# A change to a kernel

A Trainium2 kernel in raw Bass. Each change is traced through the code before it is run; then its result is given, and at the end why.

## The inputs

From the reference program:

~~~python
D_MODEL = 1024
BATCH = 1
SEQ = 1024
DEPTH = 1
MIX_WIDTH = D_MODEL
HEAD_DIM = 64
ATTN_WIDTH = MIX_WIDTH // 2
N_Q_HEADS = ATTN_WIDTH // HEAD_DIM
N_KV_HEADS = 2
KV_WIDTH = N_KV_HEADS * HEAD_DIM
TOK_WIDTH = MIX_WIDTH - ATTN_WIDTH
N_TOK_HEADS = TOK_WIDTH // HEAD_DIM
N_IN = ATTN_WIDTH + 2 * KV_WIDTH + 2 * TOK_WIDTH
CHUNK = 128
Q_BLOCK = 128
GRID_W = 64
ROPE_THETA = 10000.0
D_FF = 2816
CONV_W = 3
N_MOD = 6
EPS = 1e-6
SSM_D_INNER = D_MODEL
SSM_HEAD_DIM = 64
SSM_HEADS = SSM_D_INNER // SSM_HEAD_DIM
SSM_GROUPS = 4
SSM_STATE = 128
SSM_CONV = 4
SSM_CHUNK = 128
SSM_CONV_DIM = SSM_D_INNER + 2 * SSM_GROUPS * SSM_STATE
ATT_D = D_MODEL
ATT_HEAD_DIM = 64
ATT_HEADS = ATT_D // ATT_HEAD_DIM
ATT_BLOCK = 128
RMS_EPS = 1e-6
IN_SPLITS = (SSM_D_INNER, SSM_CONV_DIM, SSM_HEADS, ATT_D, ATT_D, ATT_D, ATT_HEADS, ATT_D, D_MODEL, D_MODEL)
IN_COLS = SSM_D_INNER + SSM_CONV_DIM + SSM_HEADS + 4 * ATT_D + ATT_HEADS + 2 * D_MODEL
_drawn_inputs = setup_inputs
def setup_inputs(seed=0):
    out = dict(first_inputs(seed))
    for name, value in second_inputs(seed + 1).items():
        if name != "x":
            out[name + "_2"] = value
    return out
def setup_inputs(seed=0):
    import zlib
    import numpy as np
    out = dict(_drawn_inputs(seed))
    spreads = {}
    factors = {'b_ada': 2.739,
     'g_norm1': 3.273,
     'g_q': 8.0,
     'g_k': 8.0,
     'g_tok_v': 6.277,
     'b_s': 8.0,
     'g_attn_out': 3.711,
     'g_tok_out': 4.104,
     'g_norm2': 3.174,
     'b_conv': 8.0,
     'conv_b_2': 2.815}
    for name, (base, spread) in spreads.items():
        noise = np.random.default_rng([zlib.crc32(name.encode()), seed]).standard_normal(out[name].shape)
        drawn = base * np.exp(spread * noise) if base else spread * noise
        out[name] = __import__('jax').numpy.asarray(drawn.astype(out[name].dtype))
    for name, factor in factors.items():
        out[name] = (out[name] * factor).astype(out[name].dtype)
    return out
~~~

## The kernel

This version passes the check below. Parts that the changes do not touch are left out, as marked.

~~~python
from contextlib import ExitStack
import numpy as np
import concourse.bass as bass
from concourse import mybir
F32 = mybir.dt.float32
F32R = mybir.dt.float32r
ACT = mybir.ActivationFunctionType
ALU = mybir.AluOpType
AX = mybir.AxisListType.X
T = 1024
KT = 8
NFF = 22
# ... lines 13 to 15 left out
HALF = (slice(0, 512), slice(512, 1024))
# ... lines 17 to 59 left out
GATE_PAIRS = [(("gs", 4), ("gs", 5)), (("gs", 6), ("gs", 7)), (("za", 0), ("za", 1)),
              (("za", 2), ("za", 3)), (("za", 4), ("za", 5)), (("ga", 0), ("ga", 1)),
              (("ga", 2), ("ga", 3)), (("ga", 4), ("ga", 5)), (("za", 6), ("ga", 6))]
def apart():
    return [("w",) + key for pair in UP_PAIRS + GATE_PAIRS for key in pair]
def places(order):
    seen = {}
    return [seen.setdefault((k, twice(n), j) if k == "w" else (k, n, j), len(seen))
            for k, n, j in order]
def twice(name):
    if name == "again":
        return "out"
    return name[:4] if name.startswith(("down", "out2")) else name
# ... lines 73 to 78 stand in the diff
        kb = 1024
        def at(name, cols, dt, off):
            return nc.alloc_sbuf_tensor_at(name, [128, cols], dt, offset=base + off)
        self.hl = at("hl", 3 * 2048, F32R, 0)
# ... lines 83 to 117 left out
        self.tiles = [i for i, s in enumerate(self.plan) if s[0] == "w"]
# ... lines 119 to 123 left out
        self.value = {}
        self.known = {}
    def sem(self, name):
        if name not in self.sems:
# ... lines 128 to 133 stand in the diff
    def wrr(self, i, n=1):
        return self.wr[:, i * 1024:(i + n) * 1024]
    def p(self, name, j=0, n=1):
        o = POFF[name] + j
        return self.par[:, o:o + n]
    def hth(self, k):
        return self.ht[:, k * 1024:(k + 1) * 1024]
    def htl(self, k):
        return self.ht[:, (8 + k) * 1024:(9 + k) * 1024]
# ... lines 143 to 147 left out
        if key not in self.sm_of:
# ... lines 149 to 154 left out
class Seven:
    def __init__(self, K, name, x, last, pairs, sums, sixth, mixed, highs, fourth=None):
        self.K, self.name, self.x, self.pairs = K, name, x, pairs
# ... lines 158 to 206 left out
        K, t = self.K, {1: 2, 2: 3, 3: 1, 5: 4}.get(k)
# ... lines 208 to 215 left out
    def value(self, t, m):
# ... lines 217 to 240 left out
class Engine:
    def __init__(self, K, name, op):
        self.K, self.name, self.op = K, name, op
# ... lines 244 to 246 left out
        self.key = None
# ... lines 248 to 251 left out
    def wait_ge(self, sem, n):
        if sem is not None and self.reached.get(sem.name, 0) < n:
            self.reached[sem.name] = n
            self.op.wait_ge(sem, n)
    def counts(self, sem_name, by, label):
        K = self.K
        K.value[sem_name] = K.value.get(sem_name, 0) + by
        if label:
            K.known[label] = K.sem(sem_name), K.value[sem_name]
        return K.sem(sem_name), by
    def done(self, *label):
        return self.counts(self.name + "_done", 1, label)
    def lands(self, sem_name, *label):
        return self.counts(sem_name, 16, label)
    def previous(self, sem_name):
        return self.K.sem(sem_name), self.K.value.get(sem_name, 0)
    def mark(self, *label):
        n = self.name + "_done"
        self.K.known[label] = self.K.sem(n), self.K.value.get(n, 0)
# ... lines 271 to 306 left out
    def fetch(self, key, count=2):
        if self.key != key:
            i = self.K.tiles[self.next_tile]
            assert self.K.plan[i][1:] == key, (self.K.plan[i], key)
            self.ahead(i, count)
            self.next_tile += 1
            self.key, self.block_of_key = key, i
        return self.slot_of[self.block_of_key]
# ... lines 315 to 332 left out
def pt2(K, u):
    r = K.wrr(12 + 4 * u, 4)
# ... lines 335 to 345 left out
    return (4, 8, 12, 17) if ORDER[p] >= 10 else (2,)
def after_fillers(e, gen):
    while e.fillers:
        e.fill(1)
# ... lines 350 to 360 stand in the diff
        yield
class TensorEngine(Engine):
    def __init__(self, K, op):
        super().__init__(K, "pe", op)
        self.emptied = [()] * 8
    def bank_free(self, b):
        for label in self.emptied[b]:
            self.wait_ge(*self.K.at(*label))
    def empties(self, pair, *labels):
        self.emptied[2 * pair] = self.emptied[2 * pair + 1] = labels
# ... lines 371 to 373 left out
        K, a = self.K, self.K.htf[:, i * 1024:(i + 1) * 1024]
# ... lines 375 to 385 left out
        K, row = self.K, self.K.w(ROWS[m])
# ... lines 387 to 392 left out
    def dense(self, key, pair, x, kt=KT, n0=0, nk=None, halves=(0, 1), bank=None, at=None,
              name=None):
        K = self.K
        if at is None:
            at = self.fetch(key), self.block_of_key, self.next_tile - 1
        s, i, tile = at
        nk = nk or kt
        for h in halves:
            b = 2 * pair + (h if bank is None else bank)
            out = K.bank(b)
            c = HALF[h]
            for j in range(kt):
                w0 = s * 2048 + n0 + j * (1024 // nk)
                wh = K.hl[:, w0:w0 + 128]
                wl = K.hl[:, w0 + 1024:w0 + 1152]
                xh, xl, ready = x(j, h)
                if j == 0:
                    self.bank_free(b)
                    self.wait_ge(*K.at("whi", i))
                    self.wait_ge(*K.at("wlo", i))
                for label in ready:
                    self.wait_ge(*K.at(*label))
                self.op.matmul(out, wh, xh[:, c], start=(j == 0), stop=False)
                self.op.matmul(out, wh, xl[:, c], start=False, stop=False)
                t = self.op.matmul(out, wl, xh[:, c], start=False, stop=(j == kt - 1))
                if j < kt - 1:
                    yield
            t.then_inc(*self.done("full", *(name or key), h))
            self.mark("used", tile)
            yield
    def two(self, key_a, pair_a, key_b, pair_b, x, first=KT):
        at_a = self.fetch(key_a, 1), self.block_of_key, self.next_tile - 1
        at_b = self.fetch(key_b, 1), self.block_of_key, self.next_tile - 1
        gens = [self.dense(key, pair, x, halves=(h,), at=at)
                for h in (0, 1) for key, pair, at in ((key_a, pair_a, at_a),
                                                      (key_b, pair_b, at_b))]
        for a, b in (gens[0:2], gens[2:4]):
            for _ in zip(a, b):
                pass
    def run(self, gen):
        for _ in gen:
            pass
    def fill(self, n):
        while n > 0 and self.fillers:
            try:
                next(self.fillers[0])
                n -= 1
            except StopIteration:
                self.fillers.pop(0)
    def flush(self):
        while self.fillers:
            self.fill(1)
    def hidden(self, name):
        K = self.K
        return lambda j, h: (K.hth(j), K.htl(j), (("hi", name, j, h), ("lo", name, j, h)))
    def sums(self, tiles, after, ncol, pair, key, bank=0):
        K = self.K
        rhs = K.c_one[:, 0:1] if ncol == 1 else K.cst[:, 256:384:64]
        self.consts()
        for label in after:
# ... lines 453 to 462 left out
        K = self.K
# ... lines 464 to 473 left out
        K = self.K
# ... lines 475 to 495 left out
        K = self.K
# ... lines 497 to 569 left out
    def scores(self, A, g, h, qt, q, kh, kl, causal, ready):
        K = self.K
        nk = (qt + 1) * 128 if causal else 1024
        pair = g % 2
        qs = K.wrr(q)[:, qt * 128:(qt + 1) * 128]
        for half in range((nk + 511) // 512):
            c = slice(half * 512, min(nk, half * 512 + 512))
            out = K.ps[pair][:, c]
            diag = causal and c.stop == nk
            self.bank_free(2 * pair + half)
            for label in ready:
                self.wait_ge(*K.at(*label))
            self.op.matmul(out, qs, K.wrr(kh)[:, c], start=True, stop=False)
            t = self.op.matmul(out, qs, K.wrr(kl)[:, c], start=False, stop=not diag)
            if diag:
                self.consts()
                self.wait_ge(*K.at("maskr"))
                t = self.op.matmul(K.ps[pair][:, nk - 128:nk], K.idr[:, :], K.maskr[:, :],
                                   start=False, stop=True)
        t.then_inc(*self.done("scores", A, g))
        free = (("top", A, g),) if causal else (("top", A, g), ("exp", A, g))
        for half in range((nk + 511) // 512):
            self.emptied[2 * pair + half] = free
    def turn(self, A, g, qt, p, causal):
        K = self.K
# ... lines 595 to 608 left out
    def back(self, A, g, qt, hi, lo, v, causal, ready):
        K = self.K
        nk = qt + 1 if causal else 8
        for gg in (g - 1, g):
            for half in range((((qt if gg == g else qt - 1) + 1 if causal else 8) + 3) // 4):
                self.wait_ge(*K.at("phi", A, gg, half))
                self.wait_ge(*K.at("plo", A, gg, half))
        for label in ready:
            self.wait_ge(*K.at(*label))
        self.bank_free(6)
        for j in range(nk):
            c0 = 128 if causal and j == qt else 0
            for n, m in enumerate((hi, lo)):
                t = self.op.matmul(K.ps[3][:, c0:256], K.wrr(v)[:, j * 128:(j + 1) * 128],
                                   m[:, j, c0:256], start=(j == 0 and n == 0),
                                   stop=(j == nk - 1 and n == 1))
        t.then_inc(*self.done("product", A, g // 2))
        self.emptied[6] = (("out", A, g // 2),)
    def attend1(self):
        K = self.K
# ... lines 629 to 635 stand in the diff
            if s == 62:
                self.spread(23, 0, "tok", ())
            if 0 <= s < 64:
                self.turn(1, s, s % 8, 18 + s % 4, False)
# ... lines 640 to 646 left out
        self.empties(0, ("toknorm", 7))
    def mix_out1(self):
        K = self.K
        def x(j, h):
            return K.hth(j), K.htl(j), (("hi", "mix", j, h), ("lo", "mix", j, h))
        self.sums([8], [("attsq", 3)], 1, 2, "att")
        at_a = self.fetch(("out", 0), 1), self.block_of_key, self.next_tile - 1
        at_b = self.fetch(("out", 1), 1), self.block_of_key, self.next_tile - 1
# ... lines 655 to 679 left out
        K = self.K
# ... lines 681 to 689 left out
        K = self.K
# ... lines 691 to 697 left out
    def ffn(self):
        K = self.K
        x = self.hidden("ffn")
        for f in range(NFF):
            if f == 0:
                at_a = self.fetch(("up", 0), 1), self.block_of_key, self.next_tile - 1
                at_b = self.fetch(("up", NFF), 1), self.block_of_key, self.next_tile - 1
# ... lines 705 to 724 left out
        K = self.K
# ... lines 726 to 742 left out
        K = self.K
# ... lines 744 to 756 left out
        K = self.K
# ... lines 758 to 766 left out
        K = self.K
# ... lines 768 to 823 left out
        at = {}
        for key, pair in ((("dtf", 0), 2), (("gs", 0), 0), (("gs", 1), 1)):
# ... lines 826 to 839 left out
        K = self.K
# ... lines 841 to 861 left out
    def ssm(self):
        K = self.K
# ... lines 864 to 883 left out
        for g in range(4):
# ... lines 885 to 925 left out
            for pr in (0, 1):
# ... lines 927 to 938 left out
                for c in range(8):
                    cc = slice(c * 128, (c + 1) * 128)
                    self.bank_free(6 + c // 4)
                    for hh in (0, 1):
                        o = (2 * pr + hh) * 64
                        a = slice(64 * hh, 64 * hh + 64)
                        t = self.op.matmul(K.ps[3][a, cc], K.xdt[:, c, o:o + 64],
                                           w(DT[2 * pr + hh])[:, cc], start=True, stop=True)
                    if c % 4 == 3:
                        t.then_inc(*self.done("ydiag", g, pr, c // 4))
                self.empties(3, ("ysum", g, pr))
                self.fill(8)
            side = norm(g)
# ... lines 952 to 958 stand in the diff
        def raw_rows(name, p, label):
# ... lines 960 to 965 stand in the diff
                self.emptied[7] = (("zasilu", p, h),)
                yield
                yield
        def gate(p):
            for h in (0, 1):
                yield from self.dense(("ga", p), 3, x, halves=(h,), bank=1)
# ... lines 972 to 975 left out
        self.run(late)
        for n, _ in enumerate(self.dense(("v", 0), 3, x)):
            if n in (0, 9):
                next(self.side)
        self.empties(3, ("vraw", 0, 0), ("vraw", 0, 1))
        for n, _ in enumerate(self.dense(("q", 0), 1, x)):
            if n in (4, 6):
                next(self.side)
        self.empties(1, ("qraw", 0, 0), ("qraw", 0, 1))
        for p in range(8):
            self.run(late)
            self.to_tokens(8, [("vraw", p, 0), ("vraw", p, 1)], 2, ("v2", p))
            self.empties(2, ("vstack2", p))
            if p < 7:
                self.fillers = [raw_rows("v", p + 1, "vraw"), raw_rows("q", p + 1, "qraw")]
                late = after_fillers(self, self.keys(p + 1))
            else:
                self.fillers = [gate(p), silu_z(p)]
                late = None
            self.fill(8)
            def sc(s):
# ... lines 997 to 1007 stand in the diff
                if 0 <= s < 16:
                    self.turn(2, 16 * p + s, s % 8, 9 + (16 * p + s) % 3, True)
                if s >= 2 and s % 2 == 0:
                    g = 16 * p + s - 1
                    hi, lo, _ = pt2(K, (g // 2) % 2)
                    self.back(2, g, (s - 1) % 8, hi, lo, 6 + (s - 1) // 8, True,
# ... lines 1014 to 1028 stand in the diff
            self.empties(n % 2, ("m1", n))
        for n in range(8):
            pair = 2 + n % 2
            self.run(self.dense(("ba", n), pair, ya))
            self.empties(pair, ("gated", n))
        for h in (0, 1):
            for n in range(8):
                pair = n % 4
                self.run(self.dense(("out2_%d" % h, n), pair, merged, halves=(h,)))
# ... lines 1038 to 1045 left out
        K = self.K
# ... lines 1047 to 1058 left out
        K = self.K
# ... lines 1060 to 1079 left out
class ScalarEngine(Engine):
# ... lines 1081 to 1085 left out
    def part_weight(self, i, u):
        K = self.K
# ... lines 1088 to 1094 left out
        self.op.activation(K.hl[:, u * 2048:u * 2048 + 1024],
                           K.raw[:, i % 3 * 1024:(i % 3 + 1) * 1024],
                           ACT.Copy).then_inc(*self.done("whi", i))
    def modulation(self, i, m, n):
        K = self.K
        if n == 1:
            self.wait_ge(*K.at("row", m))
            self.op.activation(K.w(ROWS[m])[0:1, 0:256], K.bank(2 * (1 - m))[0:1, 0:256],
                               ACT.Copy).then_inc(*self.done("row_copy", m))
    def run(self, gen):
        for _ in gen:
            pass
    def fill(self, n):
        while n > 0 and self.fillers:
            try:
                next(self.fillers[0])
                n -= 1
            except StopIteration:
                self.fillers.pop(0)
    def flush(self):
        while self.fillers:
            self.fill(1)
    def full(self, *key):
        self.wait_ge(*self.K.at("full", *key, 0))
        self.wait_ge(*self.K.at("full", *key, 1))
    def sqrt(self, pair, ncol, scale, eps, key, bank=0):
        K = self.K
# ... lines 1122 to 1124 left out
        self.op.activation(r, K.ps[pair][:, 512 * bank:512 * bank + 8 * ncol], ACT.Sqrt, bias=eps,
                           scale=scale).then_inc(*self.done("sqrt", key))
    def high(self, src, hi, h, *label):
        c = HALF[h]
        self.op.activation(hi[:, c], src[:, c], ACT.Copy).then_inc(*self.done("hi", *label))
    def sum_high(self, st, t, *after):
        K = self.K
        for label in after:
            self.wait_ge(*K.at(*label))
        for m in (0, 1):
# ... lines 1135 to 1138 left out
            self.op.activation(st.high(t, m), st.value(t, m),
                               ACT.Copy).then_inc(*self.done("thi", st.name, t, m))
    def weights_high(self, st, i, *ks):
        K = self.K
        for k in ks if i < st.n else ():
# ... lines 1144 to 1148 left out
            self.op.activation(st.parts(k)[0], st.source(i, k),
                               ACT.Copy).then_inc(*self.done("uhi", st.name, i, k))
    def first_product(self, st, i):
        K = self.K
# ... lines 1153 to 1155 left out
        self.op.activation(st.mixed(0), K.bank(st.bank(i, 0)),
                           ACT.Copy).then_inc(*self.done("first", st.name, i))
    def start(self):
        K = self.K
        self.wait_ge(*K.at("const"))
        self.op.activation(K.csilu, K.p("c", 0, 8), ACT.Silu).then_inc(*self.done("csilu"))
        self.op.activation(K.idr[:, :], K.c_id, ACT.Copy).then_inc(*self.done())
        self.op.activation(K.maskr[:, :], K.c_mask, ACT.Copy, scale=-NEG,
                           bias=NEG).then_inc(*self.done("maskr"))
    def norm1(self):
        K, w = self.K, self.K.w
# ... lines 1167 to 1183 left out
        self.ahead(K.tiles[0] - 1)
        for n in range(16):
# ... lines 1186 to 1189 left out
            self.op.activation(K.hth(j)[:, c], w(YT[j])[:, c], ACT.Identity, bias=K.mod(0, j),
                               scale=1.0).then_inc(*self.done("hi", "norm1", j, h))
    def turned_c(self, t, u):
        self.wait_ge(*self.K.at("crow", u))
        self.op.activation(self.K.w(t), self.K.w(t), ACT.Silu).then_inc(*self.done("crow_silu", u))
    def stack_high(self, src, tiles, key, scale=1.0, twice=False):
        K = self.K
# ... lines 1197 to 1205 stand in the diff
        for hh in (0, 1):
            s = slice(64 * hh, 64 * hh + 64)
            self.op.activation(v3(K.wrr(tiles[hh]))[:, :, 0:64], ps[:, :, s],
                               ACT.Copy).then_inc(*self.done("vhi", key))
    def project1(self):
        K, w = self.K, self.K.w
        self.attention = self.attend1()
        def qk_tail(p, n):
            y, s = w(18 + 2 * (p % 2)), w(19 + 2 * (p % 2))
            self.full("in", n)
            self.wait_ge(*K.at("lo", "norm1", 7, 1))
            if n >= 2:
                self.wait_ge(*K.at("rot", n - 2))
                self.wait_ge(*K.at("stacklo", "q", n - 2))
            self.op.activation(s, K.ps[p % 2][:, :], ACT.Square).then_inc(*self.done("square", n))
            self.op.activation(y, K.ps[p % 2][:, :], ACT.Copy,
                               scale=K.p("gq") if n < 4 else
# ... lines 1223 to 1232 left out
        def v_tail(p, n):
            self.full("in", n)
            self.wait_ge(*K.at("stacklo", "q", 3))
            self.op.activation(w(18 + 2 * (p % 2)), K.ps[p % 2][:, :],
                               ACT.Copy).then_inc(*self.done("vcopy"))
# ... lines 1238 to 1241 left out
        def z_tail(p, m):
            y, s = w(18 + 2 * (p % 2)), w(19 + 2 * (p % 2))
            self.full("in", 10 + m)
            if m == 0:
                self.wait_ge(*K.at("stacklo", "q", 4))
# ... lines 1247 to 1262 left out
            self.op.activation(y, K.ps[3][:, :], ACT.Copy).then_inc(*self.done("ztokens", m))
# ... lines 1264 to 1296 left out
        K = self.K
# ... lines 1298 to 1314 left out
    def turn(self, A, g, qt, hi, causal):
        K = self.K
        nk = qt + 1 if causal else 8
        par = g % 2 if nk <= 4 else 0
        for half in range((nk + 3) // 4):
            bk = (half + par) % 2
            js = range(4 * half, min(nk, 4 * half + 4))
            src = v3(K.ps[2][:, bk * 512:bk * 512 + len(js) * 128])
# ... lines 1323 to 1329 left out
        K = self.K
# ... lines 1331 to 1336 left out
        K, w = self.K, self.K.w
# ... lines 1338 to 1372 left out
        K, w = self.K, self.K.w
# ... lines 1374 to 1405 left out
        K, w, c = self.K, self.K.w, HALF[h]
# ... lines 1407 to 1416 left out
    def ffn_factor(self, h):
        K = self.K
        r = K.small(("ffn", h), 4)
        self.wait_ge(*K.at("sums", "ffn", h))
        self.op.activation(r, K.bank(4 + h)[:, 0:4], ACT.Sqrt, bias=K.eps,
                           scale=1.0 / 1024).then_inc(*self.done("sqrt", "ffn", h))
    def ffn_high(self, j, h):
        K, c = self.K, HALF[h]
        self.wait_ge(*K.at("full", *out_key(h, 7), h))
        self.wait_ge(*K.at("y", "ffn", 8 * h + j))
        self.op.activation(K.hth(j)[:, c], K.w(j)[:, c], ACT.Identity, bias=K.mod(3, j),
                           scale=1.0).then_inc(*self.done("hi", "ffn", j, h))
    def ffn(self):
        K, w = self.K, self.K.w
# ... lines 1431 to 1433 left out
        def bias(n):
# ... lines 1435 to 1448 left out
            self.op.activation(w(i), K.ps[pair][:, :], ACT.Identity, bias=K.p("bc", n),
                               scale=K.p("wc", 44 + n)).then_inc(*self.done("bias", n))
# ... lines 1451 to 1492 left out
        K = self.K
# ... lines 1494 to 1499 left out
        K, w = self.K, self.K.w
# ... lines 1501 to 1509 left out
    def norm_half(self, h):
        K, w = self.K, self.K.w
# ... lines 1512 to 1514 left out
        self.op.activation(ra, K.bank(6)[:, 0:4], ACT.Sqrt, bias=K.eps,
                           scale=1.0 / 1024).then_inc(*self.done("sqrt", "xa", h))
        self.wait_ge(*K.at("ratio2", h))
        self.op.activation(q, q, ACT.Sqrt, bias=K.eps,
                           scale=1.0 / 1024).then_inc(*self.done("sqrt", "xq", h))
# ... lines 1520 to 1523 left out
        K = self.K
# ... lines 1525 to 1550 left out
        for key in (("dtf", 0), ("gs", 0), ("gs", 1)):
            self.fetch(key, 1)
    def gates(self):
        K, w = self.K, self.K.w
        st = K.gate
        def rates():
            Y, A, E = (w(i) for i in (16, 17, 18))
            r = slice(0, 64)
            self.full("dtf", 0)
            self.op.activation(Y[r, :], K.ps[2][r, :], ACT.Identity, bias=K.p("rowb")[r, :],
                               scale=1.0).then_inc(*self.done("rates"))
# ... lines 1562 to 1568 left out
            self.op.activation(E[r, :], E[r, :], ACT.Ln, bias=K.onev[r, :],
                               scale=1.0).then_inc(*self.done("log1p"))
        def tanh(j):
# ... lines 1572 to 1574 left out
            self.op.activation(w(21 + j % 2), K.ps[(0, 1, 3, 0)[j]][:, :], ACT.Tanh,
                               scale=0.5).then_inc(*self.done("gtanh", j))
        def gated(i, t):
# ... lines 1578 to 1583 left out
            self.op.activation(w(21 if t else 22), K.ps[0 if t else 1][:, :], ACT.Tanh,
                               scale=0.5).then_inc(*self.done("gated", i, t))
# ... lines 1586 to 1620 left out
    def ssm(self):
        K, w = self.K, self.K.w
        def conv_bias(n, pair, i, key):
# ... lines 1624 to 1633 left out
            self.op.activation(w(i), K.ps[pair][:, :], ACT.Identity, bias=K.p("bc2", n),
                               scale=K.p("wc2", 48 + n)).then_inc(*self.done("xbias", n))
# ... lines 1636 to 1641 left out
        def zs(j, pair, i):
# ... lines 1643 to 1647 left out
            self.op.activation(w(i), K.ps[pair][:, :], ACT.Tanh,
                               scale=0.5).then_inc(*self.done("ztanh", j))
# ... lines 1650 to 1718 left out
    def attend2(self):
        K, w = self.K, self.K.w
# ... lines 1721 to 1745 left out
        def silu_z(p):
            x = w(23)
            self.fetch(("za", p))
            for h in (0, 1):
# ... lines 1750 to 1752 left out
                self.op.activation(x[:, HALF[h]], K.ps[3][:, 512:1024], ACT.Tanh,
                                   scale=0.5).then_inc(*self.done("zatanh", p, h))
# ... lines 1755 to 1757 left out
        def gate(p):
            self.fetch(("ga", p))
            for h in (0, 1):
# ... lines 1761 to 1763 left out
                self.op.activation(w(8)[:, HALF[h]], K.ps[3][:, 512:1024], ACT.Tanh,
                                   scale=0.5).then_inc(*self.done("gatanh", p, h))
# ... lines 1766 to 1821 left out
    def last(self):
        K, w = self.K, self.K.w
# ... lines 1824 to 1838 left out
        for h in (0, 1):
            c = HALF[h]
            for n in range(8):
# ... lines 1842 to 1852 left out
                self.op.activation(w(n)[:, c], bank, ACT.Copy,
                                   scale=K.p("gpost", n)).then_inc(*self.done("o", h, n))
# ... lines 1855 to 1860 left out
    def final_factor(self, h):
        K = self.K
        r = K.small(("final", h), 4)
        self.wait_ge(*K.at("sums", "final", h))
        self.op.activation(r, K.bank(0)[:, 0:4], ACT.Sqrt, bias=K.eps,
                           scale=1.0 / 1024).then_inc(*self.done("sqrt", "final", h))
    def final_copy(self, h):
        K = self.K
# ... lines 1869 to 1884 left out
class VectorEngine(Engine):
# ... lines 1886 to 1888 left out
        K = self.K
# ... lines 1890 to 1894 left out
    def turned_modulation(self, i, m, j):
        K = self.K
        if i < EARLY:
            src = K.htf[:, i * 1024:(i + 1) * 1024]
# ... lines 1899 to 1916 left out
    def run(self, gen):
        for _ in gen:
            pass
    def fill(self, n):
        while n > 0 and self.fillers:
            try:
                next(self.fillers[0])
                n -= 1
            except StopIteration:
                self.fillers.pop(0)
    def flush(self):
        while self.fillers:
            self.fill(1)
# ... lines 1930 to 1933 left out
        K = self.K
# ... lines 1935 to 1938 left out
        K = self.K
# ... lines 1940 to 1951 left out
        K = self.K
# ... lines 1953 to 1959 left out
        K = self.K
        self.wait_ge(*K.at("prod", st.name, i, k))
        self.wait_ge(*K.at(made, st.name, i))
        for label in free:
# ... lines 1964 to 1966 left out
    def stack_low(self, src, hi, lo, key, scale=1.0, twice=False):
        K = self.K
        for hh in (0, 1):
# ... lines 1970 to 1979 left out
        K = self.K
        ps = v3(K.ps[pair][:, :])
        self.wait_ge(*K.at("vhi", key))
        for hh in (0, 1):
# ... lines 1984 to 1989 left out
        K, w = self.K, self.K.w
# ... lines 1991 to 2040 left out
        K, w = self.K, self.K.w
# ... lines 2042 to 2120 left out
        K = self.K
# ... lines 2122 to 2139 left out
        K = self.K
# ... lines 2141 to 2146 left out
        K = self.K
# ... lines 2148 to 2161 left out
        K = self.K
# ... lines 2163 to 2168 left out
        K = self.K
# ... lines 2170 to 2186 left out
        K, w = self.K, self.K.w
# ... lines 2188 to 2245 left out
        K, w, c = self.K, self.K.w, HALF[h]
# ... lines 2247 to 2259 left out
        K = self.K
# ... lines 2261 to 2267 left out
        K, w, c = self.K, self.K.w, HALF[h]
# ... lines 2269 to 2279 left out
        K, w, c = self.K, self.K.w, HALF[h]
# ... lines 2281 to 2285 left out
        K, w = self.K, self.K.w
# ... lines 2287 to 2354 left out
        K, w, st = self.K, self.K.w, self.K.up
# ... lines 2356 to 2381 left out
        K = self.K
# ... lines 2383 to 2389 left out
        K, w = self.K, self.K.w
# ... lines 2391 to 2415 left out
        K, w = self.K, self.K.w
# ... lines 2417 to 2434 left out
        K, w = self.K, self.K.w
# ... lines 2436 to 2444 left out
        K = self.K
        self.low(K.w(j), K.hth(j), K.htl(j), h, "ssm", j, h)
    def down(self):
        K = self.K
# ... lines 2449 to 2468 left out
        for key in (("dtf", 0), ("gs", 0), ("gs", 1)):
            self.fetch(key, 1)
    def gates(self):
        K, w = self.K, self.K.w
# ... lines 2473 to 2485 left out
        def rates():
            Y, A, E, RW, ONE = (w(i) for i in (16, 17, 18, 19, 20))
# ... lines 2488 to 2552 left out
        K, w = self.K, self.K.w
# ... lines 2554 to 2697 left out
        K, w = self.K, self.K.w
# ... lines 2699 to 2764 left out
        K, w = self.K, self.K.w
# ... lines 2766 to 2820 left out
        K = self.K
# ... lines 2822 to 2829 left out
        K, w, c = self.K, self.K.w, HALF[h]
# ... lines 2831 to 2835 left out
        K, w, c = self.K, self.K.w, HALF[h]
# ... lines 2837 to 2852 left out
class GpSimd(Engine):
# ... lines 2854 to 2856 left out
        K = self.K
# ... lines 2858 to 2864 left out
    def run(self, gen):
        for _ in gen:
            pass
    def fill(self, n):
        while n > 0 and self.fillers:
            try:
                next(self.fillers[0])
                n -= 1
            except StopIteration:
                self.fillers.pop(0)
    def flush(self):
        while self.fillers:
            self.fill(1)
# ... lines 2878 to 2883 left out
        K = self.K
# ... lines 2885 to 2893 left out
        K, w = self.K, self.K.w
# ... lines 2895 to 2919 left out
        K = self.K
# ... lines 2921 to 2928 left out
        K, w = self.K, self.K.w
# ... lines 2930 to 2947 left out
        K, w = self.K, self.K.w
# ... lines 2949 to 2968 left out
        K = self.K
# ... lines 2970 to 2974 left out
        K = self.K
# ... lines 2976 to 2996 left out
        K, w = self.K, self.K.w
# ... lines 2998 to 3004 left out
        for key in (("dtf", 0), ("gs", 0), ("gs", 1)):
            self.fetch(key, 1)
    def gates(self):
        K, w = self.K, self.K.w
# ... lines 3009 to 3019 left out
        K, w = self.K, self.K.w
# ... lines 3021 to 3064 left out
        K = self.K
# ... lines 3066 to 3071 left out
        K, w = self.K, self.K.w
# ... lines 3073 to 3117 left out
        K, w = self.K, self.K.w
# ... lines 3119 to 3133 left out
        K, w, c, n = self.K, self.K.w, HALF[h], 4
# ... lines 3135 to 3155 left out
class SyncEngine(Engine):
# ... lines 3157 to 3161 left out
        K = self.K
# ... lines 3163 to 3177 left out
    def run(self, gen):
        for _ in gen:
            pass
    def fill(self, n):
        while n > 0 and self.fillers:
            try:
                next(self.fillers[0])
                n -= 1
            except StopIteration:
                self.fillers.pop(0)
    def flush(self):
        while self.fillers:
            self.fill(1)
    def load_pair(self, st, i, *ts):
        K = self.K
# ... lines 3193 to 3201 left out
        K, d, w = self.K, self.K.d, self.K.w
# ... lines 3203 to 3219 left out
        K, d = self.K, self.K.d
# ... lines 3221 to 3228 left out
        K = self.K
# ... lines 3230 to 3248 left out
        K, d = self.K, self.K.d
# ... lines 3250 to 3254 left out
        K = self.K
# ... lines 3256 to 3274 left out
        K, d, w = self.K, self.K.d, self.K.w
# ... lines 3276 to 3300 left out
        K = self.K
# ... lines 3302 to 3318 left out
        K = self.K
# ... lines 3320 to 3338 left out
        for key in (("dtf", 0), ("gs", 0), ("gs", 1)):
            self.fetch(key, 1)
    def gates(self):
        K, d, w = self.K, self.K.d, self.K.w
# ... lines 3343 to 3347 left out
        def store(i, t):
            if i >= 0:
                name, n = st.pairs[i][t]
                self.wait_ge(*K.at("gated_by", i, t))
                self.op.dma_start(d[name][n], w(21 if t else 22)
                                  ).then_inc(*self.lands("gate_out%d" % (1 - t), "stored_gated", i, t))
# ... lines 3354 to 3360 left out
        self.op.dma_start(d["rows"][0:16], w(19)[32:48, :]
                          ).then_inc(*self.lands("rows_out0", "rows_out", 0))
        self.wait_ge(*K.at("scan", 8))
        self.op.dma_start(d["rows"][16:32], w(19)[64:80, :]
                          ).then_inc(*self.lands("rows_out1", "rows_out", 1))
# ... lines 3366 to 3375 left out
    def store_residual(self, h, j):
        K = self.K
        c = HALF[h]
        self.wait_ge(*K.at("x2", h, j))
        self.op.dma_start(K.d["xres"][j][:, c], K.w(j)[:, c]
                          ).then_inc(*self.lands("xres_out%d" % j, "stored_xres", j, h))
    def rows(self, g, q):
        K, d = self.K, self.K.d
        hd = 4 * g + q
        self.op.dma_start(K.w(DT[q]), d["rows"][hd:hd + 1, :].partition_broadcast(128)
                          ).then_inc(*self.lands("rows%d" % q, "rows", hd))
    def ssm(self):
        K, d, w = self.K, self.K.d, self.K.w
# ... lines 3389 to 3391 left out
        def norm(g):
# ... lines 3393 to 3395 left out
            for pr in (0, 1):
                j = 2 * g + pr
                self.wait_ge(*K.at("yhi", g, pr))
                self.op.dma_start(d["ys"][0, j], K.wrr(17 + pr).bitcast(F32)).then_inc(
                    *self.lands("ys_out%d" % j))
                self.wait_ge(*K.at("ylo", g, pr))
                self.op.dma_start(d["ys"][1, j], K.wrr(15 + pr).bitcast(F32)).then_inc(
# ... lines 3403 to 3432 left out
    def attend2(self):
        K, d, w = self.K, self.K.d, self.K.w
        def keys(p):
            self.fetch(("k", p))
            yield from steps(16)
        def raw_rows(name, p):
            self.fetch((name, p))
            yield from steps(16)
# ... lines 3441 to 3446 stand in the diff
            self.fetch(("ga", p))
            yield from steps(16)
            self.wait_ge(*K.at("gate2", p, 0))
            self.wait_ge(*K.at("gate2", p, 1))
            self.op.dma_start(d["ga"][p], w(8)
                              ).then_inc(*self.lands("gate_out1", "stored_ga", p))
            yield
        def sums(p):
            for hh in (0, 1):
                if p:
                    self.wait_ge(*K.at("top", 2, 16 * (p - 1) + 8 * hh + 7))
                else:
                    self.wait_ge(*K.at("ydiag", 3, 1, 1))
                self.op.dma_start(w(20 + hh), d["rows"][16 + 2 * p + hh:17 + 2 * p + hh, :]
                                  .partition_broadcast(128)
                                  ).then_inc(*self.lands("fcum%d" % hh, "fcum", 2 * p + hh))
# ... lines 3463 to 3469 left out
        for p in range(8):
            if p:
                sums(p)
            self.run(late)
            if p < 7:
                self.fillers = [raw_rows("v", p + 1), raw_rows("q", p + 1)]
                late = after_fillers(self, keys(p + 1))
            else:
                self.fillers = [gate(p), silu_z(p)]
                late = None
            self.fill(8)
            for s in range(-2, 18):
                self.fill(fills(p, s))
                if late is not None and s + 2 >= 16:
                    for _ in range(5):
# ... lines 3485 to 3501 stand in the diff
            if n >= 8:
                return
            if n == 0:
# ... lines 3505 to 3510 left out
            self.op.dma_start(w(2 * n + 1), d["ya"][n]
                              ).then_inc(*self.lands("ya_in%d" % n, "ya_in", n))
            if n >= 4:
                self.wait_ge(*K.at("ya", n - 4))
            self.op.dma_start(w(16 + n % 4), d["za"][n]
                              ).then_inc(*self.lands("za_in%d" % (n % 4), "za_in", n))
            if n >= 4:
                self.wait_ge(*K.at("stored_m1", n - 4))
            self.op.dma_start(w(20 + n % 4), d["gs"][n]
                              ).then_inc(*self.lands("gs_in%d" % n, "gs_in", n))
# ... lines 3521 to 3524 left out
        for n in range(8):
# ... lines 3526 to 3528 left out
            self.op.dma_start(d["m1"][n], w(20 + n % 4)
                              ).then_inc(*self.lands("m1_out%d" % n, "stored_m1", n))
            load(n + 3)
        for n in range(8):
# ... lines 3533 to 3537 left out
            self.op.dma_start(w(20 + n % 2), d["ga"][n]
                              ).then_inc(*self.lands("ga_in%d" % (n % 2), "ga_in", n))
            self.wait_ge(*K.at("stored_m1", n))
            self.op.dma_start(w(22 + n % 2), d["m1"][n]
                              ).then_inc(*self.lands("m1_in%d" % (n % 2), "m1_in", n))
            self.fetch(("ba", n))
        self.wait_ge(*K.at("full", "ba", 7, 1))
        self.wait_ge(*K.at("stored_r1"))
        self.op.dma_start(w(16), d["r1"]).then_inc(*self.lands("r1_in", "r1_in"))
        for n in range(8):
            self.op.dma_start(w(8 + n), d["xres"][n]
                              ).then_inc(*self.lands("xres_in%d" % n, "xres_in", n))
# ... lines 3550 to 3559 left out
    def store_result(self, h, n):
        K = self.K
        self.wait_ge(*K.at("result", h, n))
        self.op.dma_start(K.d["out"][n * 128:(n + 1) * 128, HALF[h]], K.w(n)[:, HALF[h]]
                          ).then_inc(*self.lands("result_out"))
# ... lines 3565 to 3577 left out
def build_program(nc, wst, xT, crow, cst, par, bsb, rope, wsT, out, scratch):
    with ExitStack() as ctx:
        d = dict(wst=wst, xT=xT, crow=crow, cst=cst, par=par, bsb=bsb, rope=rope, wsT=wsT, out=out,
                 **scratch)
# ... lines 3582 to 3588 stand in the diff
            pe_program(K, e)
        @block.scalar
        def _(e):
            act_program(K, e)
# ... lines 3593 to 3713 left out
~~~

## The check

Each version is built for the chip and then run in the instruction-level simulator with its race detector on. The run must end, and the outputs must be finite and agree with the reference within bounds. A version can fail by a data race, a semaphore race, a deadlock, NaN or inf, wrong values, a read of memory that it has not written, or a refusal by the build. The simulator fills memory that was never written with NaN and refuses most reads of bytes that still belong to an earlier tile. The race detector takes semaphore waits and drains, with what follows from them, as order. Queue order serves between TensorE's matmuls and transposes, except in the row-tile case below; on another engine it does not order a compute instruction's write after an earlier compute instruction's read, whatever the distance. It also counts as data races, when nothing orders them, two engines on one PSUM bank and 32-partition quadrant, reads included; two matmuls from different row tiles of one tiling mode into one bank and quadrant; and two Pool instructions in which different Q7 cores both read or both write the same 16 partitions, the cores being counted from each operand's start partition. A wait on an engine's compute instruction covers its earlier compute instructions. Most reads of SBUF or PSUM bytes last written under another tensor's name are refused, padding included.

## Change 1, to the kernel above

~~~diff
--- before.py
+++ after.py
@@ -73,6 +73,7 @@
 def v3(ap, n=128):
     return ap.rearrange("p (c n) -> p c n", n=n)
 class Kernel:
+    strict = False
     def __init__(self, nc, ctx, d):
         self.nc, self.ctx, self.d = nc, ctx, d
         base = (nc.sbuf_base + 31) // 32 * 32
@@ -128,6 +129,8 @@
             self.sems[name] = self.ctx.enter_context(self.nc.semaphore(name))
         return self.sems[name]
     def at(self, *label):
+        if self.strict and label and label not in self.known:
+            import sys; print("UNKNOWN", label, file=sys.stderr)
         return self.known[label] if label in self.known else (None, 0)
     def w(self, i, n=1):
         return self.wf[:, i * 1024:(i + n) * 1024]
@@ -350,11 +353,13 @@
         yield
     yield from gen
 LAST_FILL = 12
-def fills(p, s):
+def fills(p, s, own=False):
     if s < 2:
         return (0, 3 if p == 7 else 2, 3, 3)[s + 2]
+    if p == 7 and s > LAST_FILL:
+        return {13: 1, 14: 4, 16: 3}.get(s, 0) if own else 0
     if p == 7:
-        return (2, 1, 2, 1, 2, 2, 2, 1, 2, 1, 2)[s - 2] if s <= LAST_FILL else 0
+        return (2, 1, 2, 1, 2, 2, 2, 1, 2, 1, 2)[s - 2]
     return 2 if s in (4, 6, 10, 12) else int(s < 14)
 def steps(n):
     for _ in range(n):
@@ -629,7 +634,8 @@
         def sc(s):
             h, qt = s // 8, s % 8
             k = 8 if h < 4 else 10
-            self.scores(1, s, h, qt, h, k, k + 1, False, (("stacklo", "q", h // 2), ("stacklo", "q", 4)))
+            self.scores(1, s, h, qt, h, k, k + 1, False, (("stacklo", "q", h // 2), ("stacklo", "q", 4),
+                         ("stackhi2", "q", 4, 1)))
         for s in range(-2, 66):
             if s + 2 < 64:
                 sc(s + 2)
@@ -952,7 +958,7 @@
         self.late, self.side = late, side
     def keys(self, p):
         yield from self.dense(("k", p), 0, self.hidden("ssm"))
-        self.empties(0, ("stacklo", "k", p))
+        self.empties(0, ("stackhi2", "k", p, 1), ("stacklo", "k", p))
     def attend2(self):
         K = self.K
         x = self.hidden("ssm")
@@ -960,6 +966,8 @@
             for h in (0, 1):
                 yield from self.dense((name, p), 3, x, halves=(h,), bank=1)
                 self.emptied[7] = ((label, p, h),)
+        def ys(j, h):
+            return K.hth(j), K.htl(j), (("ys", j, h),)
         def silu_z(p):
             for h in (0, 1):
                 yield from self.dense(("za", p), 3, x, halves=(h,), bank=1)
@@ -997,11 +1005,12 @@
                 h = s // 8
                 k = 2 + 2 * h
                 self.scores(2, 16 * p + s, 2 * p + h, s % 8, h, k, k + 1, True,
-                            (("stacklo", "q2", p, h), ("stacklo", "k", p, h)))
+                            (("stacklo", "q2", p, h), ("stacklo", "k", p, h),
+                             ("stackhi2", "k", p, h)))
             for s in range(-2, 18):
                 if s + 2 < 16:
                     sc(s + 2)
-                self.fill(fills(p, s))
+                self.fill(fills(p, s, True))
                 if late is not None and s + 2 >= 16:
                     for _ in range(5):
                         next(late, None)
@@ -1014,15 +1023,21 @@
                               (("vstack2", p),))
                 if p == 7 and s == LAST_FILL:
                     self.flush()
+                    at = self.fetch(("bs", 0), 1), self.block_of_key, self.next_tile - 1
+                    self.fillers = [self.dense(("bs", 0), 0, ys, halves=(0,), at=at)]
+        self.flush()
+        at_b = self.fetch(("bs", 1), 1), self.block_of_key, self.next_tile - 1
+        self.run(self.dense(("bs", 1), 1, ys, halves=(0,), at=at_b))
+        self.run(self.dense(("bs", 0), 0, ys, halves=(1,), at=at))
+        self.run(self.dense(("bs", 1), 1, ys, halves=(1,), at=at_b))
     def last(self):
         K = self.K
         def ys(j, h):
-            return K.hth(j), K.htl(j), (("ys", j),)
+            return K.hth(j), K.htl(j), (("ys", j, h),)
         def ya(j, h):
             return K.wrr(2 * j), K.wrr(2 * j + 1), (("hi", "ya", j, h), ("lo", "ya", j, h))
         def merged(j, h):
             return K.hth(j), K.htl(j), (("hi", "merged", j, h), ("lo", "merged", j, h))
-        self.two(("bs", 0), 0, ("bs", 1), 1, ys)
         for n in range(8):
             if n > 1:
                 self.run(self.dense(("bs", n), n % 2, ys))
@@ -1197,9 +1212,11 @@
         for hh in (0, 1):
             a = slice(64 * hh, 64 * hh + 64)
             o = slice(64 - 64 * hh, 128 - 64 * hh)
-            for r in (a, o) if twice else (a,):
-                t = self.op.activation(K.wrr(tiles[hh])[r, :], src[a, :], ACT.Copy, scale=scale)
-                t.then_inc(*self.done("stackhi", *key, hh))
+            self.op.activation(K.wrr(tiles[hh])[a, :], src[a, :], ACT.Copy, scale=scale
+                               ).then_inc(*self.done("stackhi", *key, hh))
+            if twice:
+                self.op.activation(K.wrr(tiles[hh])[o, :], src[a, :], ACT.Copy, scale=scale
+                                   ).then_inc(*self.done("stackhi2", *key, hh))
     def stack_values(self, pair, tiles, key):
         K = self.K
         ps = v3(K.ps[pair][:, :])
@@ -3441,6 +3458,7 @@
         def silu_z(p):
             self.fetch(("za", p))
             yield from steps(20)
+            self.load_ys(0)
             self.wait_ge(*K.at("zasilu", p, 1))
             self.op.dma_start(d["za"][p], w(23)).then_inc(*self.lands("gate_out0", "stored_za", p))
         def gate(p):
@@ -3485,17 +3503,17 @@
                         next(late, None)
                 if p == 7 and s == LAST_FILL:
                     self.flush()
-                    self.load_ys()
+                    self.load_ys(1)
             self.wait_ge(*K.at("out", 2, 8 * p + 7))
             self.op.dma_start(d["ya"][p], w(22)
                               ).then_inc(*self.lands("ya_out%d" % p, "stored_ya", p))
-    def load_ys(self):
-        K = self.K
-        self.wait_ge(*K.at("full", "za", 7, 1))
+    def load_ys(self, h):
+        K = self.K
+        self.wait_ge(*K.at("full", "za", 7, h))
         for j in range(8):
             for n, tile in enumerate((K.hth(j), K.htl(j))):
-                self.op.dma_start(tile.bitcast(F32), K.d["ys"][n, j]
-                                  ).then_inc(*self.lands("ys_in%d" % j, "ys", j))
+                self.op.dma_start(tile[:, HALF[h]].bitcast(F32), K.d["ys"][n, j][:, HALF[h]]
+                                  ).then_inc(*self.lands("ys_in%d" % (j + 8 * h), "ys", j, h))
     def last(self):
         K, d, w = self.K, self.K.d, self.K.w
         def load(n):
@@ -3582,7 +3600,7 @@
         K = Kernel(nc, ctx, d)
         for program in (sp_program, act_program, pool_program, pe_program, dve_program):
             program(K, Counting())
-        K.value = {}
+        K.value = {}; K.strict = True
         block = ctx.enter_context(nc.Block())
         @block.tensor
         def _(e):
~~~

### Trace

1. Hunks in order.
   - `Kernel.strict` and a stderr print in `Kernel.at`: no instruction, buffer or semaphore.
   - `fills(p, s, own)`: with `own`, p == 7 gets 1, 4, 3 steps at s = 13, 14, 16.
   - `attend1.sc`: one more label, `("stackhi2", "q", 4, 1)`.
   - `keys`: `empties(0, ...)` on banks 0 and 1 gains `("stackhi2", "k", p, 1)`.
   - PE `attend2`: scores gain `("stackhi2", "k", p, h)`. `("bs", 0)` half 0 becomes a filler on bank 0; the rest of bs 0 and 1 follows the loop on banks 2, 1, 3.
   - `last`: `two(("bs", 0), ...)` removed; ys label becomes `("ys", j, h)`.
   - `stack_high`: the `twice` copy gets its own label `stackhi2`; `stackhi` now marks only the first copy.
   - SP: `load_ys(h)` by halves, semaphores `ys_in0` to `ys_in15`.
   - `K.strict = True` before the real pass.

2. `fills`: for other engines `own` is False, and p == 7 beyond s = 12 still gives 0. For s = 2..12 the tuple has 11 entries and is unchanged. `dense` with one half yields 7 times in the j loop and once at the end, 8 in all; 1 + 4 + 3 = 8. The `self.flush()` after the loop finishes the generator. Consistent.

3. Is bank 0 free for bs 0 at s = 13? `sc(14)` is g = 126, pair 0, nk = 896, two halves, so `emptied[0]` and `emptied[1]` hold `("top", 2, 126)`. `sc(15)` is g = 127 on pair 1, nk = 1024, banks 2 and 3 with `("top", 2, 127)`. The first step of `dense` calls `bank_free(0)` and waits on top 126, the same label that would free the bank for another score. bs 1 waits on top 127 for banks 2 and 3. The banks close.

4. Could that wait deadlock? PE waits for top 126 before `turn(2, 125, ...)`. Score 126 was issued one trip earlier, at s = 12. The Vector order of top 126 against work that needs turn 125 is in left-out lines, so it stays open, with no printed line pointing to a cycle.

5. Does anything still read half 0 of `ht` when `load_ys(0)` writes it? At p = 7 the fillers are `[gate(p), silu_z(p)]`, so both ga halves precede za. `load_ys(0)` waits on `("full", "za", 7, 0)`, which covers every earlier matmul. The remaining za half reads `xh[:, c]` with columns 512 to 1023, disjoint from `tile[:, HALF[0]]`. Scores and `back` read `wrr`, not `ht`. Half 1 waits on `("full", "za", 7, 1)`. No read is left behind.

6. `ys_in` counts: each of the 16 semaphores takes two DMAs of 16. The second overwrites the label, so `("ys", j, h)` means 32, hi and lo both landed. The Trainium skill's DMA page says only the full increment shows that data has landed, and 32 is the full total. SP's `load_ys(0)` precedes its wait for `zasilu` 7, 1 and needs only PE's za half 0. No cycle appears here.

7. Plan order: PE fetches bs 0, then bs 1, as `two` did, with the `at` tuple built after the fetch. bs 0 half 1 reuses its slot while bs 1 holds another of three. `mark("used", tile)` is last set after half 1. Removing `two` takes no other wait with it.

8. `stack_high` at `twice`, key `("k", p)`. Before, both activations of one hh incremented under `("stackhi", *key, hh)`, and the label kept the later count. A wait on it therefore covered both reads of `src[a, :]`. Now the sequence for hh = 0 is: activation 1 reads `src[0:64]`, writes `wrr[0:64]`, gives `stackhi`; activation 2 reads `src[0:64]` again, writes `wrr[64:128]`, gives `stackhi2`. hh = 1 does the same on partitions 64 to 127.

9. Who waits for activation 2? The diff adds `stackhi2` only on PE: two score lists and one `empties`. Vector's `stack_low(self, src, hi, lo, key, scale, twice)` is not touched, so nothing there names `stackhi2`. Its body is left out, but the low part is the remainder of the same `src` after `hi`, and it must follow `stackhi`.

10. Does `stack_low` need the second copy as data? It can form both low copies from `hi[a]`, so the high bytes need not be a fault. PE waits for `stackhi2` before reading the other rows. That side closes for scores.

11. Where does `src` lie for k? `keys` runs `dense(("k", p), 0, ...)` into banks 0 and 1, then `self.empties(0, ("stackhi2", "k", p, 1), ("stacklo", "k", p))`. The pair is released by the high and low stacking themselves, so both ScalarE and VectorE read `src` directly from PSUM pair 0.

12. Bank conflict test, p = 0, hh = 0. After `stackhi` k 0 0, Vector may read banks 0 and 1 on partitions 0 to 63, quadrants 0 and 1. ScalarE's activation 2 reads the same banks and quadrants. No wait orders it after Vector's read, and Vector's wait on `stackhi` stops one count short of it. For hh = 1 the same holds on quadrants 2 and 3. If Vector waited once for hh = 1's `stackhi`, hh = 1's second read would still be uncovered. The Trainium skill's PSUM page states that ScalarE and VectorE on one bank and quadrant collide even when both only read. The check counts this as a data race. The old label closed it; the new one opens it for each p.

13. The q 4 case: its source appears to be an SBUF tile, where two reads are harmless. `z_tail` with m == 0 waits on `stacklo` q 4 before ScalarE rewrites its tiles; that no longer directly covers activation 2 of hh = 1. Other waits may cover it through `full in 10`; the deciding lines are left out. A second possible race of the same letter.

14. Weighing: the ys loads, the bs banks and the step counts hold on the printed lines. The split of `stackhi` leaves ScalarE's second PSUM read of the k rows unordered with Vector's `stack_low` on the same bank and quadrants. This depends on no rare schedule, since no wait orders the two reads. The residual doubt is the unseen body of `stack_low`. The expected failure is a PSUM bank conflict, reported as a data race.

Verdict before the run: it fails with a data race (chance of passing: 24 in 100).

### Result

The version failed with a data race.

~~~text
PsumBankConflict: PSUM bank conflict (core 0): DVE READ(ps0) and the earlier Activation READ(ps0) both use PSUM bank 0, partitions 0-31, and nothing orders them: the earlier instruction is Activation instruction #1002 and engine DVE is only synchronized with Activation instructions through #1001.
Prior Instruction I-16949 : ACT Activation out=[dt.float32r@wr_53_set+1574912:[[24576, 64], [1, 1024]]] in=[dt.float32@ps0_set:[[1024, 64], [1, 1024]], 0, 1, 0] func=ActivationFunctionType.Copy  update:S[act_done]++1
Current Instruction I-21410 : DVE TensorScalarPtr wait:S[act_done]>=1001 out=[dt.float32r@wr_53_set+3072:[[24576, 64], [1, 1024]]] in=[dt.float32@ps0_set:[[1024, 64], [1, 1024]], 1, dt.float32@wr_53_set+2048:[[24576, 64], [1, 1024]]] op0=AluOpType.mult reverse0=False op1=AluOpType.subtract reverse1=False apply_transpose=False is_tensor_scalar_addr=False is_scalar_tensor_tensor=True is_tensor_tensor_scan=False negate_second_output=False  update:S[dve_done]++1
~~~

## Trying a fix

Step 12 found this fault. Activation #1002 is its second `twice` copy, reading `ps0` bank 0, partitions 0-31; DVE waits only for `act_done` 1001, the `stackhi` copy. The repair must keep that second copy off `src`, which also closes step 13's possible read.

~~~diff
--- before.py
+++ after.py
@@ -1216,5 +1216,7 @@
                                ).then_inc(*self.done("stackhi", *key, hh))
             if twice:
-                self.op.activation(K.wrr(tiles[hh])[o, :], src[a, :], ACT.Copy, scale=scale
+                self.wait_ge(*K.at("stackhi", *key, hh))
+                self.op.activation(K.wrr(tiles[hh])[o, :],
+                                   K.wrr(tiles[hh])[a, :].bitcast(F32), ACT.Copy
                                    ).then_inc(*self.done("stackhi2", *key, hh))
     def stack_values(self, pair, tiles, key):
~~~

The second copy now reads the high rows in SBUF, already scaled and rounded, after a wait for the copy that wrote them. Both counts stay. Vector's `stackhi` wait then covers every ScalarE read of `src`. The left-out body of `stack_low` could still need the other rows. The larger risk is hidden behind this early fault: the wait for `top` 126 before turn 125, or the half loads of `ys`. Passing is somewhat likelier than failing. Chance of passing: 64 in 100.

The patched version passed the check.

The run confirms the cure in the simulator; the patched version was not run on a chip. The second copy now starts only once the first has completed. `self.empties(0, ("stackhi2", "k", p, 1), ("stacklo", "k", p))` still names a copy that no longer reads PSUM, so its `stackhi2` adds order that banks 0 and 1 do not need. Keeping the second copy off `src` is not the only repair: a wait in `stack_low` for `stackhi2` before it reads `src` would also order the two reads.

## Why change 1 failed

The check's text and the Trainium skill's PSUM page give the rule: two engines must not be in one bank and quadrant at once, reads included. Before the change both copies shared `stackhi`, whose later count covered both reads. On a chip, overlapping reads raise `PSUM_COLLISION` and mostly return wrong data. The overlap is likely, since both reads become ready after the first copy; it was not run.

The trace in hindsight. Step 12 decided it: bank 0, `hh` = 0, and "stops one count short of it", as the message bears out.

Steps 9, 10 and 11 rested on the left-out body of `stack_low`. The message settles them: DVE waits only for the first copy, reads `ps0` directly, and takes the high part from the first copy's own rows.

Step 4's doubt over a cycle at top 126 is settled for the simulator, since the patched version keeps that order and its run ended.

Step 13, on the `q` 4 source, rested on left-out lines. The patched version does not settle it for the failing one, because in the patched version the second copy no longer reads `src`.

To carry over. When a completion label that covered two reads of one PSUM source is split, check every engine that still waits on the old label, and whether any access it makes, unordered with the read that moved to the new label, shares a bank and quadrant with that read, even if both only read.
